# A change to a kernel

A Trainium2 kernel in raw Bass. Each change is traced through the code before it is run; then its result is given, and at the end why.

## The inputs

From the reference program:

~~~python
D_MODEL = 1024
BATCH = 1
SEQ = 512
DEPTH = 2
GRID_W = 64
CTX_LEN = 256
N_MIXERS = 4
D_FF = -(-8 * D_MODEL // (3 * 256)) * 256
DEEPNORM_ALPHA = (2 * DEPTH) ** 0.25
DEEPNORM_BETA = (8 * DEPTH) ** -0.25
LN_EPS = 1e-5
RMS_EPS = 1e-6
ROPE_BASE = 10000.0
CHUNK = 64
NEG_INF = -1e30
RET_HEADS = 4
RET_DK = D_MODEL // RET_HEADS
RET_DV = 2 * RET_DK
NA_HEADS = 16
NA_DH = D_MODEL // NA_HEADS
NA_WIN_ROWS = 8
NA_WIN_COLS = 16
NA_QBLOCK_W = 16
NA_BAND_W = NA_QBLOCK_W + NA_WIN_COLS
MLA_HEADS = 16
MLA_NOPE = 64
MLA_ROPE = 32
MLA_V = 64
MLA_Q_LORA = 512
MLA_KV_LORA = 256
MLA_QBLOCK = 128
HG_EXPAND = 128
HG_HEADS = D_MODEL // HG_EXPAND
HG_DI = D_MODEL // HG_HEADS
HG_FDIM = HG_HEADS * HG_EXPAND
DEPTH_2 = 1
HEAD_DIM = 64
SCALE = HEAD_DIM ** -0.5
NEG_INF_2 = -1e30
EPS = 1e-6
A_GROUPS = ((128, 1), (512, 4), (2048, 16))
A_HEADS_PER_GROUP = 4
A_HEADS = A_HEADS_PER_GROUP * len(A_GROUPS)
A_WIDTH = A_HEADS * HEAD_DIM
A_OUT = A_HEADS_PER_GROUP * HEAD_DIM
def setup_inputs(seed=0):
    out = dict(first_inputs(seed))
    for name, value in second_inputs(seed + 1).items():
        if name != "x":
            out[name + "_2"] = value
    return out
def setup_inputs(seed=0):
    import zlib
    import numpy as np
    out = dict(_drawn_inputs(seed))
    spreads = {}
    factors = {'ada_b': 4.115, 'na_rpb': 64.0, 'lru_ba_2': 46.386, 'lru_bx_2': 23.389}
    for name, (base, spread) in spreads.items():
        noise = np.random.default_rng([zlib.crc32(name.encode()), seed]).standard_normal(out[name].shape)
        drawn = base * np.exp(spread * noise) if base else spread * noise
        out[name] = jnp.asarray(drawn.astype(out[name].dtype))
    for name, factor in factors.items():
        out[name] = (out[name] * factor).astype(out[name].dtype)
    return out
~~~

## The kernel

This version passes the check below. Parts that the changes do not touch are left out, as marked.

~~~python
from collections import deque
from contextlib import ExitStack
import numpy as np
import concourse.bass as bass
from concourse import mybir
from concourse.alu_op_type import AluOpType as ALU
F32 = mybir.dt.float32
F32R = mybir.dt.float32r
ACT = mybir.ActivationFunctionType
AX = mybir.AxisListType.X
P = 128
D = 1024
KD = D // P
NCTX, NLAT = 256, 512
NTOK = NCTX + NLAT
CTX, LAT = 0, 1
TOKENS = {CTX: NCTX, LAT: NLAT}
START = {CTX: 0, LAT: NCTX}
BOTH, ONLY_LAT = (CTX, LAT), (LAT,)
FF = -(-8 * D // (3 * 256)) * 256
KF = FF // P
KMAX = 8
FF_CHUNKS = [(a, min(KMAX, KF - a)) for a in range(0, KF, KMAX)]
ALPHA = 4 ** 0.25
LN_EPS, RMS_EPS = 1e-5, 1e-6
NEG = -1e30
GRID = 64
ROWS = NLAT // GRID
RET_HEADS, RET_DK, RET_DV = 4, 256, 512
NA_HEADS, HEAD = 16, 64
QB, BAND, WIN = 16, 32, 16
BAND0 = [int(v) for v in np.clip(np.arange(GRID // QB) * QB - WIN // 2, 0, GRID - BAND)]
RPB_ROWS, RPB_COLS, RPB_WIDE = 15, 31, 64
REL = QB + BAND
GROUP_HEADS, DIL_GROUPS, MOBA_HEADS = 4, 3, 8
LRU_TILES = 4
ADA_REST, ADA_ALL = (2, 3, 4, 5), (0, 1, 2, 3, 4, 5)
VECS = {}
def _vec(name, n):
    VECS[name] = (sum(k for _, k in VECS.values()), n)
# ... lines 41 to 44 left out
NVEC = sum(k for _, k in VECS.values())
class Queue:
    def __init__(self, engine, sem):
        self.engine, self.sem, self.count, self.met = engine, sem, 0, {}
    def wait(self, tokens):
        for t in tokens:
            if t is None:
                continue
            if isinstance(t, list):
                self.wait(t)
                continue
            sem, value = t
            if self.met.get(id(sem), 0) < value:
                self.met[id(sem)] = value
                self.engine.wait_ge(sem, value)
    def put(self, build, *after):
        self.wait(after)
        self.count += 1
        build().then_inc(self.sem, 1)
        return self.sem, self.count
    def quiet(self, build, *after):
        self.wait(after)
        build()
    def dma(self, out, in_, slot, *after):
        self.wait(after)
        slot[1] += 16
        self.engine.dma_start(out, in_).then_inc(slot[0], 16)
        return slot[0], slot[1]
class Ring:
    def __init__(self, slots):
        self.slots, self.free, self.at = slots, [[] for _ in slots], 0
    def take(self):
        i = self.at % len(self.slots)
        assert self.free[i] is not None, "slot still in use"
        after, self.free[i] = self.free[i], None
        self.at += 1
        return i, self.slots[i], after
    def give(self, i, *tokens):
        self.free[i] = list(tokens)
class Block:
    def __init__(self, dram, key=None):
        self.dram, self.tiles, self.key = dram, dram.shape[-1] // P, key
def weight_plan(w):
    plan, trickle = [], deque()
    def start_trickle(layer, chunks):
        trickle.extend(Block(w[f"ada_{layer}"][b], (layer, b)) for c in chunks for b in range(KD * c, KD * c + KD))
    def end_trickle():
        while trickle:
            plan.append(trickle.popleft())
    def add(name, *index):
        block = w[name]
        for i in index:
            block = block[i]
        plan.append(Block(block))
        if trickle:
            plan.append(trickle.popleft())
    def ffn(name13, name2):
        for c, (f0, n) in enumerate(FF_CHUNKS):
            for f in range(f0, f0 + n):
                add(name13, f)
                add(name13, KF + f)
            for o in range(KD):
                add(f"{name2}_{c}", o)
    def ret_out(h):
        for o in range(KD):
            add("ret_out", h, o)
# ... lines 111 to 128 left out
    for pair in range(NA_HEADS // 2):
# ... lines 130 to 142 left out
    for pair in range(MOBA_HEADS // 2):
# ... lines 144 to 153 left out
def program(nc, a, w, out):
    stack = ExitStack()
    sems = []
    def sem(name):
        s = stack.enter_context(nc.semaphore(name))
        sems.append(s)
        return s
    def dma_slot(name):
        return [sem(name), 0]
    pe, act, dve, pool, sp = (Queue(engine, sem(f"done_{name}")) for name, engine in (
        ("pe", nc.tensor), ("act", nc.scalar), ("dve", nc.vector), ("pool", nc.gpsimd), ("sp", nc.sync)))
    V, S, G, T = nc.vector, nc.scalar, nc.gpsimd, nc.tensor
    class Map:
        def __init__(self, start, end):
            self.at, self.end = start, end
        def sb(self, name, shape, dt=F32):
            size = int(np.prod(shape[1:])) * mybir.dt.size(dt)
            at = (self.at + 31) // 32 * 32
            assert at + size <= self.end, f"{name}: {at + size} > {self.end}"
            self.at = at + size
            return nc.alloc_sbuf_tensor_at(name, list(shape), dt, offset=at)
    keep = Map((nc.sbuf_base + 31) // 32 * 32, nc.sbuf_usable_end)
    h_lat = keep.sb("h_lat", [P, KD, NLAT])
    x_lat = [keep.sb(f"x_lat_{s}", [P, KD, NLAT], F32R) for s in ("hi", "lo")]
    ctx_start = keep.at
    h_ctx = keep.sb("h_ctx", [P, KD, NCTX])
    x_ctx = [keep.sb(f"x_ctx_{s}", [P, KD, NCTX], F32R) for s in ("hi", "lo")]
    ctx_end = keep.at
    NRAW, NSPLIT, AHEAD = 3, 3, 2
    w_raw = keep.sb("w_raw", [P, NRAW, KMAX * P])
    w_hi = keep.sb("w_hi", [P, NSPLIT, KMAX * P], F32R)
    w_lo = keep.sb("w_lo", [P, NSPLIT, KMAX * P], F32R)
    TMPS = 2
    tmp = keep.sb("tmp", [P, TMPS, NLAT])
    total = {g: keep.sb(f"total{g}", [P, TOKENS[g]])[:, :] for g in BOTH}
# ... lines 189 to 199 left out
    banks = [stack.enter_context(nc.psum_tensor(f"bank{i}", [P, 512], F32)) for i in range(8)]
    lin = Ring(banks[0:4])
    att = Ring(banks[4:7])
    last = Ring(banks[7:8])
    def vc(name, i=0, n=1):
        c = VECS[name][0] + i
        return vec[:, c:c + n]
    def fence():
        return [(q.sem, q.count) for q in (pe, act, dve, pool) if q.count]
# ... lines 209 to 215 left out
    eps_col = {}
    for i, e in enumerate((LN_EPS, RMS_EPS)):
        eps_col[e] = small[:, i:i + 1]
        eps_set = pool.put(lambda: G.memset(eps_col[e], e))
    plan = weight_plan(w)
    h_ready = {}
    raw_sem = [dma_slot(f"loaded_w{i}") for i in range(NRAW)]
    raw_free = [[] for _ in range(NRAW)]
    raw_token, split_token, split_free = {}, {}, [[] for _ in range(NSPLIT)]
    state = {"fetched": 0, "used": 0, "split": 0, "taken": 0}
    tiles_of_split = []
    def fetch_next():
        i = state["fetched"]
        state["fetched"] += 1
        slot, block = i % NRAW, plan[i]
        if i in x_loads:
            g, dst, x = x_loads[i]
            h_ready.update({(k, g): [sp.dma(dst[:, k, :], x[:, k, :], x_sem[g])] for k in range(KD)})
        raw_token[i] = sp.dma(w_raw[:, slot, 0:block.tiles * P], block.dram, raw_sem[slot], raw_free[slot])
    def use_next():
        i = state["used"]
        state["used"] += 1
        while state["fetched"] < min(i + NRAW, len(plan)):
            fetch_next()
        raw, block = i % NRAW, plan[i]
        n = block.tiles * P
        src = w_raw[:, raw, 0:n]
        if block.key is not None and block.key[0] == "scale":
            raw_free[raw] = [first_scale_block(block.key[1], src, raw_token[i])]
            return
        if block.key is not None:
            raw_free[raw] = [modulation_block(*block.key, src, raw_token[i])]
            return
        j = state["split"]
        state["split"] += 1
        to = j % NSPLIT
        hi, lo = w_hi[:, to, 0:n], w_lo[:, to, 0:n]
        t_hi = act.put(lambda: S.activation(hi, src, ACT.Copy), raw_token[i], split_free[to])
        t_lo = dve.put(lambda: V.tensor_tensor(lo, src, hi.bitcast(F32), ALU.subtract), t_hi, split_free[to])
        raw_free[raw] = [t_lo]
        split_token[j] = t_lo
        tiles_of_split.append(block.tiles)
    def take_weights(kt):
        j = state["taken"]
        state["taken"] += 1
        while state["split"] <= j + AHEAD and state["used"] < len(plan):
            use_next()
        assert tiles_of_split[j] == kt, (j, tiles_of_split[j], kt)
        return j
    background = deque()
    def advance(works):
        while works:
            try:
                next(works[0])
                return
            except StopIteration:
                works.popleft()
    def tick(n=1):
        for _ in range(n):
            advance(background)
    def drain():
        while background:
            advance(background)
    class Split:
        def __init__(self, parts):
            self.parts, self.ready, self.read = parts, {}, []
        def ap(self, part, k, g):
            return self.parts[g][part][:, k, :]
    def linear(x, kt, groups, ticks=1):
        i = take_weights(kt)
        slot = i % NSPLIT
        taken = {g: lin.take() for g in groups}
        outs, done, steps = {}, 0, 0
        pe.wait([split_token[i]])
        for g in reversed(groups):
            index, bank, after = taken[g]
            o = bank[:, 0:TOKENS[g]]
            pe.wait([after])
            for k in range(kt):
                hi, lo = (t[:, slot, k * P:(k + 1) * P] for t in (w_hi, w_lo))
                pe.wait([x.ready[k, g]])
                pe.quiet(lambda: T.matmul(o, hi, x.ap(0, k, g), start=k == 0, stop=False))
                pe.quiet(lambda: T.matmul(o, hi, x.ap(1, k, g), start=False, stop=False))
                low = lambda: T.matmul(o, lo, x.ap(0, k, g), start=False, stop=k == kt - 1)
                if k < kt - 1:
                    pe.quiet(low)
                else:
                    token = pe.put(low)
                steps += 1
                while done < ticks * steps // (kt * len(groups)) and steps < kt * len(groups):
                    advance(background)
                    done += 1
            outs[g] = (index, o, token)
        split_free[slot] = [token]
        x.read = [token]
        tick(ticks - done)
        return [outs[g] for g in groups]
    tmp_ring = Ring([tmp[:, i, :] for i in range(TMPS)])
    def put_split(x, k, g, src, ready, cols=slice(None), view=None, src_view=None):
        hi, lo = x.ap(0, k, g), x.ap(1, k, g)
        if view is not None:
            hi, lo = view(hi), view(lo)
        t_hi = act.put(lambda: S.activation(hi, src, ACT.Copy), ready, x.read)
        t_lo = dve.put(lambda: V.tensor_tensor(lo, src, hi.bitcast(F32), ALU.subtract), t_hi, x.read)
        x.ready.setdefault((k, g), [])
        x.ready[k, g] = x.ready[k, g] + [t_lo]
        return [t_hi, t_lo]
    silu_cols = act.put(lambda: S.activation(cond_cols[:, :, :], cond_cols[:, :, :], ACT.Silu), cond_cols_loaded)
    silu_cond = act.put(lambda: S.activation(cond[:, :], cond[:, :], ACT.Silu), cond_loaded)
    mod_ready = {}
    def modulation_block(layer, b, weights, loaded):
        c = b // KD
        for g in range(2):
            t = dve.put(lambda: V.tensor_tensor_reduce(
                out=dot_out[:, :], in0=weights, in1=cond[:, g * D:(g + 1) * D], scale=1.0, scalar=0.0,
                op0=ALU.mult, op1=ALU.add, accum_out=mod[layer][:, b, g:g + 1]), loaded, silu_cond,
                state.get("dot"))
            state["dot"] = [t]
        if b % KD == KD - 1:
            finish_chunk(layer, c, mod[layer][:, KD * c:KD * c + KD, :], t)
        return t
    def finish_chunk(layer, c, src, t):
        dst = mod[layer][:, KD * c:KD * c + KD, :]
        bias = vc("ada_b", 48 * layer + KD * c, KD).unsqueeze(2).to_broadcast([P, KD, 2])
        done = dve.put(lambda: V.tensor_tensor(dst, src, bias, ALU.add), t, consts)
        if c in (1, 4):
            done = dve.put(lambda: V.tensor_scalar(dst, dst, 1.0, None, ALU.add), done)
        mod_ready[layer, c] = done
        return done
    scale_bank = {}
    def first_scale_block(b, weights, loaded):
        if b == 0:
            scale_bank["at"], scale_bank["bank"], scale_bank["free"] = att.take()
        bank = scale_bank["bank"]
        pe.wait([loaded, silu_cols, scale_bank["free"]])
        for k in range(KD):
            call = lambda: T.matmul(bank[:, 2 * b:2 * b + 2], weights[:, k * P:(k + 1) * P], cond_cols[:, k, :],
                                    start=k == 0, stop=k == KD - 1)
            if k < KD - 1:
                pe.quiet(call)
            else:
                t = pe.put(call)
        if b == KD - 1:
            att.give(scale_bank["at"], finish_chunk(0, 1, bank[:, 0:2 * KD].rearrange("p (k g) -> p k g", g=2), t))
        return t
    def need_mod(layer, c):
        while (layer, c) not in mod_ready:
            use_next()
        return mod_ready[layer, c]
    def mod_col(layer, c, k, g):
        j = 0 if g == LAT else 1
        return mod[layer][:, 8 * c + k, j:j + 1]
    PHASE, END = keep.at, keep.end // 32 * 32
    H = {CTX: h_ctx, LAT: h_lat}
    X = Split({CTX: x_ctx, LAT: x_lat})
    def to_x(k, g, src, t):
        X.ready[k, g] = []
        return put_split(X, k, g, src, t)
    def one_apart(n, begin, end):
        begun = begin(0)
        for k in range(n):
            after = begin(k + 1) if k + 1 < n else None
            end(k, begun)
            begun = after
    def modulate(layer, c, groups):
        shift, scale = need_mod(layer, c), need_mod(layer, c + 1)
        for g in groups:
            def begin(k):
                ti, t_ap, after = tmp_ring.take()
                x, h = t_ap[:, 0:TOKENS[g]], H[g][:, k, :]
                t = dve.put(lambda: V.tensor_scalar(x, h, mod_col(layer, c + 1, k, g), mod_col(layer, c, k, g),
                                                    ALU.mult, ALU.add), after, h_ready[k, g], shift, scale)
                h_ready[k, g] = [pool.put(lambda: G.tensor_scalar(h, h, ALPHA, 1.0, ALU.mult, ALU.mult), t)]
                return ti, x, t
            def end(k, begun):
                ti, x, t = begun
                tmp_ring.give(ti, *to_x(k, g, x, t))
            one_apart(KD, begin, end)
    def add_gated(layer, c, o, groups, outs, sum_up=False):
        gate_ready = need_mod(layer, c)
        for (i, bank, t), g in zip(outs, groups):
            h = H[g][:, o, :]
            t2 = dve.put(lambda: V.scalar_tensor_tensor(h, bank, mod_col(layer, c, o, g), h, ALU.mult, ALU.add),
                         t, h_ready[o, g], gate_ready)
            h_ready[o, g] = [t2]
            lin.give(i, t2)
            if sum_up and o:
                before = H[g][:, 0, :] if o == 1 else total[g]
                total_ready[g] = [pool.put(lambda: G.tensor_tensor(total[g], before, h, ALU.add), t2, total_ready[g])]
    total_ready = {g: [] for g in BOTH}
    def open_sums(g):
        i, bank, free = att.take()
        return dict(i=i, bank=bank[:, 0:TOKENS[g]], free=free, g=g)
    def add_squares(sums, k, src, ready, last_k, later=False):
        close_sums(sums)
        ti, t_ap, after = tmp_ring.take()
        sq = t_ap[:, 0:TOKENS[sums["g"]]]
        t = act.put(lambda: S.activation(sq, src, ACT.Square), ready, after)
        def product():
            sums["token"] = pe.put(lambda: T.matmul(sums["bank"], ones_mean[:, :], sq, start=k == 0, stop=k == last_k),
                                   t, sums["free"], ones_set)
            tmp_ring.give(ti, sums["token"])
        sums["pending"] = product
        if not later:
            close_sums(sums)
    def close_sums(sums):
        if sums.get("pending"):
            sums.pop("pending")()
    def rstd_rows(sums, scale, eps, rows, rows_free):
        close_sums(sums)
        t = act.put(lambda: S.activation(rows, sums["bank"], ACT.Sqrt, bias=eps, scale=scale), sums["token"], rows_free, eps_set)
        att.give(sums["i"], t)
        return dve.put(lambda: V.reciprocal(rows, rows), t)
    norm_vec_used = [[]]
    def layer_norm(which, groups, layer=None, c=None):
        gain, shift_ln = vc("ln_g", which * KD, KD), vc("ln_b", which * KD, KD)
        vec_ready = consts
        if layer is not None:
            shift, scale = need_mod(layer, c), need_mod(layer, c + 1)
            for x, src in ((4, gain), (5, shift_ln)):
                vec_ready = dve.put(lambda: V.tensor_scalar(norm_vec[:, x, :], src, ALPHA, None, ALU.mult), norm_vec_used[0])
            for g in groups:
                col = 0 if g == LAT else 1
                a_, b_ = (mod[layer][:, KD * (c + x):KD * (c + x + 1), col] for x in (1, 0))
                G_, B_ = norm_vec[:, 2 * g, :], norm_vec[:, 2 * g + 1, :]
                dve.put(lambda: V.tensor_tensor(G_, gain, a_, ALU.mult), scale, norm_vec_used[0])
                t = dve.put(lambda: V.tensor_tensor(B_, shift_ln, a_, ALU.mult), scale, norm_vec_used[0])
                vec_ready = dve.put(lambda: V.tensor_tensor(B_, B_, b_, ALU.add), t, shift)
        stats = {}
        for g in reversed(groups):
            n = TOKENS[g]
            i, bank, free = att.take()
            t = pe.put(lambda: T.matmul(bank[:, 0:n], ones_mean[:, :], total[g], start=True, stop=True),
                       free, ones_set, total_ready[g])
            stats[g] = sums = open_sums(g)
            for k in range(KD):
                h = H[g][:, k, :]
                t_c = dve.put(lambda: V.tensor_tensor(h, h, bank[:, 0:n], ALU.subtract), t, h_ready[k, g])
                add_squares(sums, k, h, t_c, KD - 1)
            att.give(i, t_c)
            sums["mean_read"] = t
        for g in reversed(groups):
            n, sums, rows = TOKENS[g], stats[g], total[g]
            t_rows = rstd_rows(sums, 1.0, eps_col[LN_EPS], rows, sums["mean_read"])
            def begin(k):
                h = H[g][:, k, :]
                t_n = dve.put(lambda: V.tensor_tensor(h, h, rows, ALU.mult), t_rows)
                total_ready[g] = [t_n]
                if layer is None:
                    h_ready[k, g] = [pool.put(lambda: G.tensor_scalar(h, h, gain[:, k:k + 1], shift_ln[:, k:k + 1],
                                                                      ALU.mult, ALU.add), t_n)]
                    return
                ti, t_ap, after = tmp_ring.take()
                x = t_ap[:, 0:n]
                t_x = act.put(lambda: S.activation(x, h, ACT.Identity, bias=norm_vec[:, 2 * g + 1, k:k + 1],
                                                   scale=norm_vec[:, 2 * g, k:k + 1]), t_n, after, vec_ready)
                h_ready[k, g] = [pool.put(lambda: G.tensor_scalar(h, h, norm_vec[:, 4, k:k + 1], norm_vec[:, 5, k:k + 1],
                                                                  ALU.mult, ALU.add), t_x, vec_ready)]
                norm_vec_used[0] = [t_x, h_ready[k, g]]
                return ti, x, t_x
            def end(k, begun):
                if begun:
                    ti, x, t_x = begun
                    tmp_ring.give(ti, *to_x(k, g, x, t_x))
            one_apart(KD, begin, end)
    def rms_norm(sums, gain, finish):
        rows = total[LAT]
        t_rows = rstd_rows(sums, 1.0, eps_col[RMS_EPS], rows, total_ready[LAT])
        def begin(k):
            ti, t_ap, free = tmp_ring.take()
            x = t_ap[:, 0:NLAT]
            t = dve.put(lambda: V.scalar_tensor_tensor(x, H[LAT][:, k, :], vc(gain, k), rows, ALU.mult, ALU.mult),
                        t_rows, free, h_ready[k, LAT])
            total_ready[LAT] = [t]
            return ti, x, t
        def end(k, begun):
            ti, x, t = begun
            tmp_ring.give(ti, *finish(k, x, t))
        one_apart(KD, begin, end)
    def ffn(name, groups, prev, add):
        m = Map(PHASE, END)
        hid = Split({g: [m.sb(f"{name}_hid{g}{s}", [P, KMAX, TOKENS[g]], F32R) for s in ("hi", "lo")] for g in groups})
        silu = Ring([m.sb(f"{name}_silu{i}", [P, NTOK]) for i in range(2)])
        hid.read = prev
        silu.free = [prev, prev]
        for f0, nf in FF_CHUNKS:
            for j in range(nf):
                si, s_ap, free = silu.take()
                t_silu = {}
                for (i, bank, t), g in zip(linear(X, KD, groups), groups):
                    cols = slice(START[g], START[g] + TOKENS[g])
                    t_silu[g] = act.put(lambda bank=bank, cols=cols, s_ap=s_ap: S.activation(s_ap[:, cols], bank, ACT.Silu), t, free)
                    lin.give(i, t_silu[g])
                ended = []
                for (i, bank, t), g in zip(linear(X, KD, groups), groups):
                    cols = slice(START[g], START[g] + TOKENS[g])
                    t2 = dve.put(lambda bank=bank, cols=cols, s_ap=s_ap: V.tensor_tensor(s_ap[:, cols], bank, s_ap[:, cols], ALU.mult), t, t_silu[g])
                    lin.give(i, t2)
                    hid.ready[j, g] = []
                    ended += put_split(hid, j, g, s_ap[:, cols], t2)
                silu.give(si, *ended)
            for o in range(KD):
                add(o, linear(hid, nf, groups), f0 + nf == KF)
    m = Map(PHASE, END)
    ret_q = m.sb("ret_q", [P, 2, NTOK])
    ret_k = m.sb("ret_k", [P, 2, NTOK])
    ret_vt = m.sb("ret_vt", [P, NTOK])
    ret_v = m.sb("ret_v", [P, NTOK // P, RET_DV])
    y_hi = {g: m.sb(f"ret_y_hi{g}", [P, 4, TOKENS[g]], F32R) for g in BOTH}
    y_at = m.at
    y_lo = {g: m.sb(f"ret_y_lo{g}", [P, 4, TOKENS[g]], F32R) for g in BOTH}
    over = Map(y_at, m.at)
    gate = {g: over.sb(f"ret_gate{g}", [P, 4, TOKENS[g]]) for g in BOTH}
    scores = m.sb("ret_scores", [P, NTOK // P, NLAT])
    scores_ctx = m.sb("ret_scores_ctx", [P, NCTX // P, NCTX])
    WIDE = NLAT + 3 * P
# ... lines 532 to 536 left out
    rope_sem = dma_slot("loaded_rope")
    for dst, src in zip(rope, (a["cos"], a["sin"])):
        rope_loaded = pool.dma(dst[:, :], src, rope_sem)
    dist_sem = dma_slot("loaded_dist")
# ... lines 541 to 546 left out
    near_ready, near_used = [None], [None]
    def decay_tables(h):
        near_ready[0] = []
        half = WIDE // 2
        for c0 in (0, half):
            i0, d_ap, f0 = tmp_ring.take()
            i1, e_ap, f1 = tmp_ring.take()
            d, e1, e2 = d_ap[:, 0:half], e_ap[:, 0:half], near[:, c0:c0 + half]
            t0 = pool.dma(d, w["dist"][:, c0:c0 + half], dist_sem, f0)
            yield
            t = dve.put(lambda: V.tensor_scalar(e1, d, 0.0, None, ALU.max), t0, f1)
            t = act.put(lambda: S.activation(e1, e1, ACT.Exp, scale=log_gamma[:, h:h + 1]), t, lg_ready)
            t_f = pool.put(lambda: G.affine_select(out=e1, in_=e1, compare_op=ALU.is_ge, fill=0.0,
                                                   base=c0 - 3 * P, pattern=[[1, half]], channel_multiplier=-1), t)
            t = dve.put(lambda: V.tensor_scalar(e2, d, 0.0, None, ALU.min), t0, near_used[0])
            t = act.put(lambda: S.activation(e2, e2, ACT.Exp, scale=neg_lg[:, 4 + h:5 + h]), t, lg_ready)
            t_b = pool.put(lambda: G.affine_select(out=e2, in_=e2, compare_op=ALU.is_ge, fill=0.0,
                                                   base=3 * P - c0, pattern=[[-1, half]], channel_multiplier=1), t)
            n = min(half, NLAT + P - c0)
            fo = far[:, c0:c0 + n]
            t_fo = act.put(lambda: S.activation(fo, d[:, 0:n], ACT.Exp, bias=far_bias[:, h:h + 1],
                                                scale=log_gamma[:, h:h + 1]), t0, lg_ready, near_used[0])
            yield
            t_n = dve.put(lambda: V.tensor_tensor(e2, e2, e1, ALU.add), t_f, t_b)
            t_e = act.put(lambda: S.activation(e1[:, 0:n], d[:, 0:n], ACT.Exp, bias=far_bias[:, 4 + h:5 + h],
                                               scale=neg_lg[:, 4 + h:5 + h]), t_n)
            yield
            t_far = dve.put(lambda: V.tensor_tensor(fo, fo, e1[:, 0:n], ALU.add), t_fo, t_e)
            near_ready[0] += [t_n, t_far]
            tmp_ring.give(i0, t_e)
            tmp_ring.give(i1, t_far)
    for _ in decay_tables(0):
        pass
    need_mod(0, 0), need_mod(0, 1)
    for g in (LAT, CTX):
        use_next()
        modulate(0, 0, (g,))
    ret = {"q": {}, "k": {}, "v": [], "gate": {}, "s_read": [], "qk_read": [], "v_read": [], "y_read": [],
           "s_ready": {}, "vt_read": [], "sq_read": []}
    Y = Split({g: [y_hi[g], y_lo[g]] for g in BOTH})
    def ret_project_qk(h):
        for name, dst in (("q", ret_q), ("k", ret_k)):
            for half in range(2):
                outs = linear(X, KD, BOTH, 5)
                i, bank, t = outs[0]
                ret[name][half, CTX] = [act.put(lambda bank=bank, half=half, dst=dst: S.activation(
                    dst[:, half, 0:NCTX], bank, ACT.Copy), t, ret["qk_read"])]
                lin.give(i, *ret[name][half, CTX])
                i, bank, t = outs[1]
                lat = slice(NCTX, NTOK)
                if half == 0:
                    t1 = act.put(lambda bank=bank, dst=dst: S.activation(dst[:, 0, lat], bank, ACT.Copy), t, ret["qk_read"])
                    lin.give(i, t1)
                    continue
                i0, t_ap, free = tmp_ring.take()
                i1, u_ap, free1 = tmp_ring.take()
                x1, x2, p1, p2 = dst[:, 0, lat], dst[:, 1, lat], t_ap[:, 0:NLAT], u_ap[:, 0:NLAT]
                ta = dve.put(lambda bank=bank, p1=p1: V.tensor_tensor(p1, bank, rope[1][:, :], ALU.mult), t, free, rope_loaded)
                tb = dve.put(lambda bank=bank, x2=x2: V.tensor_tensor(x2, bank, rope[0][:, :], ALU.mult), t, ret["qk_read"])
                lin.give(i, tb)
                tc = pool.put(lambda x1=x1, p2=p2: G.tensor_tensor(p2, x1, rope[1][:, :], ALU.mult), t1, free1, rope_loaded)
                td = pool.put(lambda x1=x1: G.tensor_tensor(x1, x1, rope[0][:, :], ALU.mult), tc)
                te = dve.put(lambda x2=x2, p2=p2: V.tensor_tensor(x2, x2, p2, ALU.add), tb, tc)
                tf = dve.put(lambda x1=x1, p1=p1: V.tensor_tensor(x1, x1, p1, ALU.subtract), td, ta)
                tmp_ring.give(i0, tf)
                tmp_ring.give(i1, te)
                ret[name][0, LAT], ret[name][1, LAT] = [tf], [te]
    def ret_v_tiles(j, ts):
        ret["vt_read"] = []
        for s0, ns in ((2, 4), (0, 2)):
            i, bank, free = att.take()
            for s in range(ns):
                cols = slice((s0 + s) * P, (s0 + s + 1) * P)
                t = pe.put(lambda: T.transpose(bank[:, s * P:(s + 1) * P], ret_vt[:, cols], ident[:, :]), ts, free, consts)
            t2 = dve.put(lambda: V.tensor_copy(
                ret_v[:, s0:s0 + ns, j * P:(j + 1) * P], bank[:, 0:ns * P].rearrange("p (s c) -> p s c", c=P)), t, ret["v_read"])
# ... lines 623 to 668 left out
    def ret_readout():
        for g in (LAT, CTX):
# ... lines 671 to 702 left out
            yield
    def ret_out(sum_up=False):
        for o in range(KD):
            add_gated(0, 2, o, BOTH, linear(Y, 4, BOTH), sum_up)
        ret["y_read"] = Y.read
# ... lines 708 to 794 left out
    na_y = Split({LAT: [m.sb(f"na_y_{s}", [P, KD, NLAT], F32R) for s in ("hi", "lo")]})
# ... lines 796 to 806 left out
    na_y.read = prev
# ... lines 808 to 811 left out
    rpb_dram = nc.dram_tensor("rpb_padded", [NA_HEADS * RPB_ROWS, RPB_WIDE], F32)
    half_rows = NA_HEADS * RPB_ROWS // 2
    pad = tmp[0:half_rows, 0, 0:2 * RPB_WIDE].rearrange("p (a c) -> p a c", a=2)
    ti, _, free = tmp_ring.take()
    if ti != 0:
        tmp_ring.give(ti, *free)
        ti, _, free = tmp_ring.take()
# ... lines 819 to 823 left out
    rpb_copies = nc.dram_tensor("rpb_copies", [QB, rpb_size], F32)
    copy_sem = dma_slot("copied_rpb")
    rpb_stored = pool.dma(rpb_copies.ap(), bass.AP(rpb_dram.ap().tensor, 0, [[0, QB], [1, rpb_size]]), copy_sem, rpb_stored)
    BAND_START = [BAND0[n] - QB * n + QB for n in range(4)]
    VARIANT = [0, 1, 1, 2]
    grid = lambda ap: ap.rearrange("p (r c) -> p r c", c=GRID)
    vt_read = [prev]
    def na_head_bias(head):
        ri, rel, rfree = na_rel.take()
        for r in range(ROWS):
            src = bass.AP(rpb_copies.ap().tensor, (head * RPB_ROWS + 7 - r) * RPB_WIDE + 15,
                          [[rpb_size - 1, QB], [RPB_WIDE, ROWS], [1, REL]])
            t = pool.dma(rel[r * QB:(r + 1) * QB, :, :], src, rel_sem[ri], rfree, rpb_stored)
        bi, bias, bfree = na_bias.take()
        ts = []
        for v, n in enumerate((0, 1, 3)):
            b0 = BAND_START[n]
            ts.append(pool.put(lambda v=v, b0=b0: G.tensor_tensor(
                bias[:, v, :].rearrange("p (r c) -> p r c", c=BAND), rel[:, :, b0:b0 + BAND],
                na_mask[:, v:v + 1, :].to_broadcast([P, ROWS, BAND]), ALU.add), t, bfree, mask_loaded))
        na_rel.give(ri, *ts)
        return bi, bias, ts
    plain = lambda ap: ap
    def na_pair(pair):
        qi, q, qfree = na_q.take()
        (i, bank, t), = linear(X, KD, ONLY_LAT, 4)
        tq = act.put(lambda: S.activation(q[:, :].rearrange("p (n r c) -> p r n c", r=ROWS, c=QB),
                                          bank.rearrange("p (r n c) -> p r n c", r=ROWS, c=QB),
                                          ACT.Copy, scale=HEAD ** -0.5), t, qfree)
        lin.give(i, tq)
        ki, kk, kfree = na_k.take()
        tk = []
        for (i, bank, t), g in zip(linear(X, KD, BOTH, 4), BOTH):
            tk.append(act.put(lambda bank=bank, g=g: S.activation(kk[:, START[g]:START[g] + TOKENS[g]], bank, ACT.Copy), t, kfree))
            lin.give(i, tk[-1])
        vi, vv, vfree = na_v.take()
        tv = []
        for (i, bank, t), g in zip(linear(X, KD, BOTH, 4), BOTH):
            dst = na_vt[:, START[g]:START[g] + TOKENS[g]]
            if g == LAT:
                dst, bank = dst.rearrange("p (c r) -> p r c", r=ROWS), grid(bank)
            tv.append(act.put(lambda: S.activation(dst, bank, ACT.Copy), t, vt_read[0]))
            lin.give(i, tv[-1])
        tiles = [na_vt[:, s * P:(s + 1) * P] for s in range(2)]
        for n in range(4):
            for u in range(2):
                c0 = NCTX + ROWS * (BAND0[n] + QB * u)
                tiles.append(na_vt[:, c0:c0 + P])
        v_ready = []
        for c0 in range(0, 10, 4):
            nt = min(4, 10 - c0)
            i, bank, free = att.take()
            for c in range(nt):
                t = pe.put(lambda c=c, c0=c0, bank=bank: T.transpose(bank[:, c * P:(c + 1) * P], tiles[c0 + c], ident[:, :]), tv, free)
            t2 = dve.put(lambda c0=c0, nt=nt, bank=bank: V.tensor_copy(vv[:, c0:c0 + nt, :], bank[:, 0:nt * P].rearrange("p (s c) -> p s c", c=P)), t, vfree)
            att.give(i, t2)
            v_ready.append(t2)
        vt_read[0] = [t]
        jobs = []
        drain()
        biases = [na_head_bias(2 * pair + e) for e in range(2)]
        for n in range(4):
            for e in range(2):
                rows = slice(64 * e, 64 * e + 64)
                bi, bias, b_ready = biases[e]
                lhsT = q[rows, n * P:(n + 1) * P]
                keys = grid(kk[rows, NCTX:NTOK])[:, :, BAND0[n]:BAND0[n] + BAND]
                def bias_read(ts, n=n, bi=bi):
                    if n == 3:
                        na_bias.give(bi, *ts)
                def finish(bank, t, n=n):
                    view = lambda ap: grid(ap)[:, :, QB * n:QB * n + QB]
                    return put_split(na_y, pair, LAT, bank.rearrange("p (r c) -> p r c", c=QB), t, view=view)
                def done(t, n=n):
                    if n == 3:
                        na_q.give(qi, t)
                        na_k.give(ki, t)
                        na_v.give(vi, t)
# ... lines 902 to 909 left out
    for pair in range(NA_HEADS // 2):
# ... lines 911 to 917 left out
    PATTERNS = (("w", 0, 4, 1024), ("d4", 4, 4, 256), ("d16", 8, 4, 256), ("c", 12, 8, 640))
# ... lines 919 to 921 left out
    def relative_bias():
        table_loaded = pool.dma(table[:, :], a["table"], table_sem)
        for name, h0, nh, width in PATTERNS:
            by_distance = nc.dram_tensor(f"toeplitz_{name}", [nh, width], F32)
            for c0 in range(0, width, NLAT):
# ... lines 927 to 938 left out
                tmp_ring.give(pi, t)
                pool.wait([stored])
                tmp_ring.give(qi, stored)
                yield
            copies = nc.dram_tensor(f"toeplitz_copies_{name}", [P, nh * width], F32)
# ... lines 944 to 951 left out
    sums = open_sums(LAT)
# ... lines 953 to 957 left out
    o_a = Split({LAT: [m.sb(f"o_a_{s}", [P, 2, NLAT], F32R) for s in ("hi", "lo")]})
    o_b = Split({LAT: [m.sb(f"o_b_{s}", [P, 4, NLAT], F32R) for s in ("hi", "lo")]})
    o_c = Split({LAT: [m.sb(f"o_c_{s}", [P, 4, NLAT], F32R) for s in ("hi", "lo")]})
    for x in (o_a, o_b, o_c):
        x.read = prev
    merge_start = m.at
    DIL_KEYS = NLAT + 2 * P
# ... lines 965 to 978 left out
    def diagonals(name, head, width, base, step, cols):
        copies, pitch = toep[name]
        return bass.AP(copies.ap().tensor, head * width + base, [[pitch + step, P], [1, cols]])
    bias_sem = [dma_slot(f"loaded_dil_bias{i}") for i in range(2)]
    def dil_head_bias(j):
        bi, bias, free = dil_bias.take()
        pool.dma(bias[:, 0:U0W], diagonals("w", j, 1024, 508, -4, U0W), bias_sem[bi], free, toep["copied"])
        pool.dma(bias[:, U0W:U0W + P], diagonals("d4", j, 256, 127, -1, P), bias_sem[bi])
        t = pool.dma(bias[:, U0W + P:U0W + 2 * P], diagonals("d16", j, 256, 127, -1, P), bias_sem[bi])
        return bi, bias, [t]
    dil = {"read": [prev], "vt": [prev]}
    by4 = lambda ap: ap.rearrange("p (i r) -> p r i", r=4)
    def v_tiles(dst, sources, ready, free_v):
        ts = []
        for c0 in range(0, len(sources), 4):
            nt = min(4, len(sources) - c0)
            i, bank, free = att.take()
            for c in range(nt):
                t = pe.put(lambda c=c, c0=c0, bank=bank: T.transpose(bank[:, c * P:(c + 1) * P], sources[c0 + c], ident[:, :]), ready, free)
            t2 = dve.put(lambda c0=c0, nt=nt, bank=bank: V.tensor_copy(dst(c0, nt), bank[:, 0:nt * P].rearrange("p (s c) -> p s c", c=P)), t, free_v)
            att.give(i, t2)
            ts.append(t2)
        return ts, t
    def dilated_pair(jp):
        ready = []
# ... lines 1004 to 1015 left out
            ts, t = v_tiles(lambda c0, nt, g=g: dil_v[:, 4 * g + c0:4 * g + c0 + nt, :], src, tv, dil["read"])
# ... lines 1017 to 1021 left out
        for r in range(4):
            for e in range(2):
                rows = slice(64 * e, 64 * e + 64)
                bi, bias, b_ready = biases[e]
                def bias_read(ts, r=r, bi=bi):
                    if r == 3:
                        dil_bias.give(bi, *ts)
                def finish(bank, t, r=r):
                    return put_split(o_a, jp, LAT, bank, t, view=lambda ap: by4(ap)[:, r, :])
                def done(t, r=r):
                    if r == 3:
                        dil["read"] = [t]
# ... lines 1034 to 1043 left out
    for which, name in enumerate(("lru_wa", "lru_wx")):
# ... lines 1045 to 1067 left out
        (i, bank, t), = linear(X, KD, ONLY_LAT, 4)
# ... lines 1069 to 1081 left out
        for which, (dst, b) in enumerate(((r, "lru_ba"), (ig, "lru_bx"))):
# ... lines 1083 to 1119 left out
    mb_sem = [dma_slot(f"loaded_moba_bias{i}") for i in range(2)]
    def moba_pair(pair):
        (i, bank, t), = linear(X, KD, ONLY_LAT, 4)
        qi, q, free = mq.take()
# ... lines 1124 to 1141 left out
        for n in range(4):
            for e in range(2):
                rows = slice(64 * e, 64 * e + 64)
                bi, bias, b_ready = biases[e]
                def bias_read(ts, n=n, bi=bi):
                    if n == 3:
                        mb.give(bi, *ts)
                def finish(bank, t, n=n):
                    return put_split(o_c, pair, LAT, bank, t, view=lambda ap: ap[:, n * P:(n + 1) * P])
                def done(t, n=n):
                    if n == 3:
                        mq.give(qi, t)
                        mk.give(ki, t)
                        mv.give(vi, t)
# ... lines 1156 to 1161 left out
    for pair in range(MOBA_HEADS // 2):
# ... lines 1163 to 1166 left out
    merged = Split({LAT: [m.sb(f"merged_{s}", [P, KD, NLAT], F32R) for s in ("hi", "lo")]})
    merged.read = prev
# ... lines 1169 to 1173 left out
    for o in range(KD):
        si, mixed, sfree = sum_r.take()
        t_sum = None
        for branch, (x, kt) in enumerate(((o_a, 2), (o_b, 4), (o_c, 4))):
# ... lines 1178 to 1189 left out
        sum_r.give(si, *put_split(merged, o, LAT, mixed[:, :], t_sum))
    def add_plain(o, outs, sums):
        (i, bank, t), = outs
        h = H[LAT][:, o, :]
        t2 = dve.put(lambda: V.tensor_tensor(h, bank, h, ALU.add), t, h_ready[o, LAT])
        h_ready[o, LAT] = [t2]
        lin.give(i, t2)
        if sums:
            add_squares(sums, o, h, t2, KD - 1, later=True)
    sums = open_sums(LAT)
# ... lines 1200 to 1203 left out
    sums = open_sums(LAT)
    ffn("ffn2", ONLY_LAT, prev, lambda o, outs, end: add_plain(o, outs, sums if end else None))
    out_sem = dma_slot("stored_out")
    def store(k, ap, t):
        end = sp.dma(out[:, k, :], ap, out_sem, t)
        sp.wait([end])
        return [end]
    rms_norm(sums, "g_final", store)
    assert state["used"] == len(plan) and state["taken"] == state["split"]
    stack.close()
def _blocks(m):
    K, N = m.shape
    return np.ascontiguousarray(m.reshape(K // P, P, N // P, P).transpose(2, 1, 0, 3)).reshape(N // P, P, K)
def _cols(v):
    return np.ascontiguousarray(v.reshape(-1, P).T)
def _buckets(dist):
    d = np.maximum(dist, 0)
    df = np.maximum(d, 1).astype(np.float32)
    large = 16 + (np.log(df / np.float32(16)) / np.float32(np.log(2048 / 16)) * np.float32(16)).astype(np.int32)
    return np.where(d < 16, d, np.minimum(large, 31))
def _one_hot(dist, valid, width):
    hot = np.zeros((33, width), np.float32)
    row = np.where(valid, _buckets(dist), 32)
    hot[row, np.arange(len(dist))] = 1.0
    hot[32, len(dist):] = 1.0
    return hot
# ... lines 1230 to 1255 left out
def kernel(**inputs):
# ... lines 1257 to 1267 left out
        for c, (f0, k) in enumerate(FF_CHUNKS):
# ... lines 1269 to 1287 left out
    for which, group in enumerate((acts, wts)):
        for name, array in group.items():
            arrays[f"in_{name}"] = array
            aps[which][name] = nc.dram_tensor(f"in_{name}", list(array.shape), mybir.dt.from_np(array.dtype),
                                              kind="ExternalInput").ap()
    out = nc.dram_tensor("out_t", [P, KD, NLAT], F32, kind="ExternalOutput")
# ... lines 1294 to 1297 left out
~~~

## The check

Each version is built for the chip and then run in the instruction-level simulator with its race detector on. The run must end, and the outputs must be finite and agree with the reference within bounds. A version can fail by a data race, a semaphore race, a deadlock, NaN or inf, wrong values, a read of memory that it has not written, or a refusal by the build. The simulator fills memory that was never written with NaN and refuses most reads of bytes that still belong to an earlier tile. The race detector takes semaphore waits and drains, with what follows from them, as order. Queue order serves between TensorE's matmuls and transposes, except in the row-tile case below; on another engine it does not order a compute instruction's write after an earlier compute instruction's read, whatever the distance. It also counts as data races, when nothing orders them, two engines on one PSUM bank and 32-partition quadrant, reads included; two matmuls from different row tiles of one tiling mode into one bank and quadrant; and two Pool instructions in which different Q7 cores both read or both write the same 16 partitions, the cores being counted from each operand's start partition. A wait on an engine's compute instruction covers its earlier compute instructions. Most reads of SBUF or PSUM bytes last written under another tensor's name are refused, padding included.

## Change 1, to the kernel above

~~~diff
--- before.py
+++ after.py
@@ -281,35 +281,43 @@
             self.parts, self.ready, self.read = parts, {}, []
         def ap(self, part, k, g):
             return self.parts[g][part][:, k, :]
+    def multiply(x, kt, i, g, ticks):
+        slot = i % NSPLIT
+        index, bank, after = lin.take()
+        o = bank[:, 0:TOKENS[g]]
+        pe.wait([split_token[i], after])
+        done = 0
+        for k in range(kt):
+            hi, lo = (t[:, slot, k * P:(k + 1) * P] for t in (w_hi, w_lo))
+            pe.wait([x.ready[k, g]])
+            pe.quiet(lambda: T.matmul(o, hi, x.ap(0, k, g), start=k == 0, stop=False))
+            pe.quiet(lambda: T.matmul(o, hi, x.ap(1, k, g), start=False, stop=False))
+            low = lambda: T.matmul(o, lo, x.ap(0, k, g), start=False, stop=k == kt - 1)
+            if k < kt - 1:
+                pe.quiet(low)
+            else:
+                token = pe.put(low)
+            while done < ticks * (k + 1) // kt:
+                advance(background)
+                done += 1
+        split_free[slot] = [token]
+        x.read = [token]
+        return index, o, token
     def linear(x, kt, groups, ticks=1):
         i = take_weights(kt)
-        slot = i % NSPLIT
-        taken = {g: lin.take() for g in groups}
-        outs, done, steps = {}, 0, 0
-        pe.wait([split_token[i]])
-        for g in reversed(groups):
-            index, bank, after = taken[g]
-            o = bank[:, 0:TOKENS[g]]
-            pe.wait([after])
-            for k in range(kt):
-                hi, lo = (t[:, slot, k * P:(k + 1) * P] for t in (w_hi, w_lo))
-                pe.wait([x.ready[k, g]])
-                pe.quiet(lambda: T.matmul(o, hi, x.ap(0, k, g), start=k == 0, stop=False))
-                pe.quiet(lambda: T.matmul(o, hi, x.ap(1, k, g), start=False, stop=False))
-                low = lambda: T.matmul(o, lo, x.ap(0, k, g), start=False, stop=k == kt - 1)
-                if k < kt - 1:
-                    pe.quiet(low)
-                else:
-                    token = pe.put(low)
-                steps += 1
-                while done < ticks * steps // (kt * len(groups)) and steps < kt * len(groups):
-                    advance(background)
-                    done += 1
-            outs[g] = (index, o, token)
-        split_free[slot] = [token]
-        x.read = [token]
-        tick(ticks - done)
+        outs, left = {}, ticks
+        for n, g in enumerate(reversed(groups)):
+            share = left if n == len(groups) - 1 else ticks * 2 // 3
+            left -= share
+            outs[g] = multiply(x, kt, i, g, share)
         return [outs[g] for g in groups]
+    def linear_pair(x, kt, context_late, ticks=1):
+        if not context_late:
+            return linear(x, kt, BOTH, ticks), linear(x, kt, BOTH, ticks)
+        blocks = [take_weights(kt), take_weights(kt)]
+        lat = [multiply(x, kt, i, LAT, 6) for i in blocks]
+        drain()
+        return [[multiply(x, kt, i, CTX, 0), o] for i, o in zip(blocks, lat)]
     tmp_ring = Ring([tmp[:, i, :] for i in range(TMPS)])
     def put_split(x, k, g, src, ready, cols=slice(None), view=None, src_view=None):
         hi, lo = x.ap(0, k, g), x.ap(1, k, g)
@@ -377,20 +385,24 @@
             after = begin(k + 1) if k + 1 < n else None
             end(k, begun)
             begun = after
-    def modulate(layer, c, groups):
+            if k % 2:
+                yield
+    def at_once(pieces):
+        for _ in pieces:
+            pass
+    def modulate(layer, c, g):
         shift, scale = need_mod(layer, c), need_mod(layer, c + 1)
-        for g in groups:
-            def begin(k):
-                ti, t_ap, after = tmp_ring.take()
-                x, h = t_ap[:, 0:TOKENS[g]], H[g][:, k, :]
-                t = dve.put(lambda: V.tensor_scalar(x, h, mod_col(layer, c + 1, k, g), mod_col(layer, c, k, g),
-                                                    ALU.mult, ALU.add), after, h_ready[k, g], shift, scale)
-                h_ready[k, g] = [pool.put(lambda: G.tensor_scalar(h, h, ALPHA, 1.0, ALU.mult, ALU.mult), t)]
-                return ti, x, t
-            def end(k, begun):
-                ti, x, t = begun
-                tmp_ring.give(ti, *to_x(k, g, x, t))
-            one_apart(KD, begin, end)
+        def begin(k):
+            ti, t_ap, after = tmp_ring.take()
+            x, h = t_ap[:, 0:TOKENS[g]], H[g][:, k, :]
+            t = dve.put(lambda: V.tensor_scalar(x, h, mod_col(layer, c + 1, k, g), mod_col(layer, c, k, g),
+                                                ALU.mult, ALU.add), after, h_ready[k, g], shift, scale)
+            h_ready[k, g] = [pool.put(lambda: G.tensor_scalar(h, h, ALPHA, 1.0, ALU.mult, ALU.mult), t)]
+            return ti, x, t
+        def end(k, begun):
+            ti, x, t = begun
+            tmp_ring.give(ti, *to_x(k, g, x, t))
+        yield from one_apart(KD, begin, end)
     def add_gated(layer, c, o, groups, outs, sum_up=False):
         gate_ready = need_mod(layer, c)
         for (i, bank, t), g in zip(outs, groups):
@@ -441,22 +453,21 @@
                 dve.put(lambda: V.tensor_tensor(G_, gain, a_, ALU.mult), scale, norm_vec_used[0])
                 t = dve.put(lambda: V.tensor_tensor(B_, shift_ln, a_, ALU.mult), scale, norm_vec_used[0])
                 vec_ready = dve.put(lambda: V.tensor_tensor(B_, B_, b_, ALU.add), t, shift)
-        stats = {}
-        for g in reversed(groups):
-            n = TOKENS[g]
+        def normalise(g):
+            n, rows = TOKENS[g], total[g]
             i, bank, free = att.take()
             t = pe.put(lambda: T.matmul(bank[:, 0:n], ones_mean[:, :], total[g], start=True, stop=True),
                        free, ones_set, total_ready[g])
-            stats[g] = sums = open_sums(g)
+            sums = open_sums(g)
             for k in range(KD):
                 h = H[g][:, k, :]
                 t_c = dve.put(lambda: V.tensor_tensor(h, h, bank[:, 0:n], ALU.subtract), t, h_ready[k, g])
                 add_squares(sums, k, h, t_c, KD - 1)
+                if k % 2:
+                    yield
             att.give(i, t_c)
-            sums["mean_read"] = t
-        for g in reversed(groups):
-            n, sums, rows = TOKENS[g], stats[g], total[g]
-            t_rows = rstd_rows(sums, 1.0, eps_col[LN_EPS], rows, sums["mean_read"])
+            t_rows = rstd_rows(sums, 1.0, eps_col[LN_EPS], rows, t)
+            yield
             def begin(k):
                 h = H[g][:, k, :]
                 t_n = dve.put(lambda: V.tensor_tensor(h, h, rows, ALU.mult), t_rows)
@@ -477,7 +488,10 @@
                 if begun:
                     ti, x, t_x = begun
                     tmp_ring.give(ti, *to_x(k, g, x, t_x))
-            one_apart(KD, begin, end)
+            yield from one_apart(KD, begin, end)
+        at_once(normalise(LAT))
+        if CTX in groups:
+            background.append(normalise(CTX))
     def rms_norm(sums, gain, finish):
         rows = total[LAT]
         t_rows = rstd_rows(sums, 1.0, eps_col[RMS_EPS], rows, total_ready[LAT])
@@ -491,7 +505,7 @@
         def end(k, begun):
             ti, x, t = begun
             tmp_ring.give(ti, *finish(k, x, t))
-        one_apart(KD, begin, end)
+        at_once(one_apart(KD, begin, end))
     def ffn(name, groups, prev, add):
         m = Map(PHASE, END)
         hid = Split({g: [m.sb(f"{name}_hid{g}{s}", [P, KMAX, TOKENS[g]], F32R) for s in ("hi", "lo")] for g in groups})
@@ -502,12 +516,14 @@
             for j in range(nf):
                 si, s_ap, free = silu.take()
                 t_silu = {}
-                for (i, bank, t), g in zip(linear(X, KD, groups), groups):
+                late = f0 + j == 0 and CTX in groups
+                products = linear_pair(X, KD, True) if late else (linear(X, KD, groups), None)
+                for (i, bank, t), g in zip(products[0], groups):
                     cols = slice(START[g], START[g] + TOKENS[g])
                     t_silu[g] = act.put(lambda bank=bank, cols=cols, s_ap=s_ap: S.activation(s_ap[:, cols], bank, ACT.Silu), t, free)
                     lin.give(i, t_silu[g])
                 ended = []
-                for (i, bank, t), g in zip(linear(X, KD, groups), groups):
+                for (i, bank, t), g in zip(products[1] or linear(X, KD, groups), groups):
                     cols = slice(START[g], START[g] + TOKENS[g])
                     t2 = dve.put(lambda bank=bank, cols=cols, s_ap=s_ap: V.tensor_tensor(s_ap[:, cols], bank, s_ap[:, cols], ALU.mult), t, t_silu[g])
                     lin.give(i, t2)
@@ -575,19 +591,19 @@
             near_ready[0] += [t_n, t_far]
             tmp_ring.give(i0, t_e)
             tmp_ring.give(i1, t_far)
-    for _ in decay_tables(0):
-        pass
+    at_once(decay_tables(0))
     need_mod(0, 0), need_mod(0, 1)
-    for g in (LAT, CTX):
-        use_next()
-        modulate(0, 0, (g,))
+    use_next()
+    at_once(modulate(0, 0, LAT))
+    background.append(modulate(0, 0, CTX))
     ret = {"q": {}, "k": {}, "v": [], "gate": {}, "s_read": [], "qk_read": [], "v_read": [], "y_read": [],
            "s_ready": {}, "vt_read": [], "sq_read": []}
     Y = Split({g: [y_hi[g], y_lo[g]] for g in BOTH})
     def ret_project_qk(h):
         for name, dst in (("q", ret_q), ("k", ret_k)):
+            pair = linear_pair(X, KD, h == 0 and name == "q", 5)
             for half in range(2):
-                outs = linear(X, KD, BOTH, 5)
+                outs = pair[half]
                 i, bank, t = outs[0]
                 ret[name][half, CTX] = [act.put(lambda bank=bank, half=half, dst=dst: S.activation(
                     dst[:, half, 0:NCTX], bank, ACT.Copy), t, ret["qk_read"])]
@@ -853,12 +869,13 @@
         lin.give(i, tq)
         ki, kk, kfree = na_k.take()
         tk = []
-        for (i, bank, t), g in zip(linear(X, KD, BOTH, 4), BOTH):
+        k_outs, v_outs = linear_pair(X, KD, pair == 0, 4)
+        for (i, bank, t), g in zip(k_outs, BOTH):
             tk.append(act.put(lambda bank=bank, g=g: S.activation(kk[:, START[g]:START[g] + TOKENS[g]], bank, ACT.Copy), t, kfree))
             lin.give(i, tk[-1])
         vi, vv, vfree = na_v.take()
         tv = []
-        for (i, bank, t), g in zip(linear(X, KD, BOTH, 4), BOTH):
+        for (i, bank, t), g in zip(v_outs, BOTH):
             dst = na_vt[:, START[g]:START[g] + TOKENS[g]]
             if g == LAT:
                 dst, bank = dst.rearrange("p (c r) -> p r c", r=ROWS), grid(bank)
~~~

### Trace

1. The hunks, in order.
 - `multiply`: one block times one token group. It touches weight slot `i % NSPLIT`, one `lin` bank, `x.ready`, `split_free` and `x.read`, and advances the background.
 - `linear`: now a loop over `multiply`, with ticks shared out 2/3 to the first group.
 - `linear_pair`: two blocks at once. If `context_late`, both LAT products come first, then `drain()`, then both CTX products.
 - `one_apart`: a generator that yields after odd k. `at_once` runs a generator out. `modulate` takes one group.
 - `layer_norm`: `normalise(g)` is a generator. LAT runs at once and CTX goes on `background`. It touches `att` banks, `tmp`, `total`, `norm_vec` and `h`.
 - `rms_norm`: wrapped in `at_once`.
 - `ffn`: the first j uses `linear_pair` when CTX is present.
 - Start-up: one `use_next()`, LAT modulated at once, CTX in the background.
 - `ret_project_qk` and `na_pair`: `linear_pair` for q/k halves and for K/V.

2. `multiply` and `linear` alone. For `linear(X, 8, BOTH, 5)`, the LAT share is 5*2//3 = 3 and CTX gets 2. At kt = 8, k = 0 gives 3*1//8 = 0 and k = 7 gives 3, so every tick is spent. The LAT pass takes a `lin` slot and then the CTX pass takes one. `split_free[slot]` is written after each pass, ending on the CTX token. That token is later on PE, and a wait on it covers the earlier LAT matmuls. For this route the weight slot is protected exactly until its last reader.

3. Could a tick at k = 7 overwrite the slot before `split_free[slot]` is set? A background piece would have to call `use_next` to write weights. `modulate` calls `need_mod`, but `need_mod(0, 0), need_mod(0, 1)` ran earlier, so the key is present and no block is used. `normalise` calls none, since `need_mod` sits in the outer function. These printed pieces do not touch the weight slots.

4. PSUM banks in `linear_pair`. The late route calls `lin.take()` four times: LAT, LAT, CTX, CTX. `lin = Ring(banks[0:4])` has four slots. In `na_pair` the q bank is given back by `lin.give(i, tq)` before K/V. In `ret_project_qk` each outs entry is given before the next name. The non-late route also holds four at most. The assertion `self.free[i] is not None` holds, and background statistics use `att` banks 4-6, away from these accumulation groups.

5. Weight blocks in `linear_pair`, late: `blocks = [take_weights(kt), take_weights(kt)]`. The constants are `NRAW, NSPLIT, AHEAD = 3, 3, 2`, which the diff does not alter. By hand at the first use, h = 0 and name "q":
 - First call: j = 0, and `while state["split"] <= j + AHEAD` runs until split = 3. Blocks 0, 1, 2 lie in slots 0, 1, 2.
 - Second call: j = 1, and the condition is split <= 3. With split = 3 it holds, so `use_next()` runs until one more weight block is split, number 3. There `to = j % NSPLIT` = 3 % 3 = 0.
 - Slot 0 holds block 0, whose matmuls have not been emitted. `t_hi = act.put(... S.activation(hi, src, ACT.Copy), raw_token[i], split_free[to])` waits on `split_free[0]`, which is still `[]`.

6. Does something else order this write against block 0's reads? `multiply(x, kt, 0, LAT, 6)` has `slot = 0` and `pe.wait([split_token[0], after])`. `split_token[0]` is the DVE count of block 0's lo subtraction, earlier than block 3's. Next comes `pe.wait([x.ready[k, g]])`, DVE tokens of the LAT modulation, which `at_once(modulate(0, 0, LAT))` emitted before `linear_pair`. `after` for the first `lin` slot is `[]`. No PE wait reaches block 3's ACT or DVE instruction before the first LAT matmul. In the other direction, ACT waits only for the raw DMA of block 3, whose slot is freed by splits and modulation blocks and not by this matmul. `raw_free` of such blocks is a DVE token. So ACT's write of `w_hi[:, 0, :]` and TensorE's read of it are unordered. DVE's write of `w_lo` slot 0 is likewise unordered with the third matmul.

7. Was this covered before? In the old `linear`, the call for block 1 came after block 0's matmuls and after `split_free[slot] = [token]`, so block 3's split waited for them. The new order takes the second block before that token exists. The left-out lines of `weight_plan` decide which modulation blocks lie between weight blocks, but not that block 3 is split by the second call; `state["used"] < len(plan)` is true this early in the plan.

8. The consequence past LAT: after `drain()`, `multiply(x, kt, 0, CTX, 0)` waits on `x.ready[k, CTX]`, DVE tokens of a modulation emitted after block 3's subtraction. Those waits place the CTX reads after the overwrite, so slot 0 gives block 3's weights there. The CTX q half is then computed from other weights, which also makes values wrong. The same holds at `pair == 0` in `na_pair` and at the first ffn j: block n+3 lands in slot n % 3.

9. Scratch slots. `one_apart` yields with `begun` holding a taken `tmp` slot. Could foreground `tmp_ring.take()` assert? In `ret_project_qk` the takes come after `linear_pair` returned, and `drain()` had run by then. In `na_pair`, q uses no tmp and the drain comes inside the K/V pair. No clash there.

10. `normalise(CTX)`: the mean bank and the sums bank take two of the three `att` slots. `rstd_rows(..., t)` waits for the PE mean read of `total[g]` before it overwrites the rows, and `sums["token"]` covers it as well. `norm_vec` is written before both groups. The writes of X ctx wait on `x.read`. The start-up load of `h_ctx` depends on `x_loads`, which is left out; `h_ready[k, g]` is looked up only when the background piece runs, after further fetches.

11. Weighing. The unordered pair in steps 5 and 6 exists on every schedule, because it follows from missing waits, and it comes at the first q product, before any output exists. The wrong CTX weights of step 8 would show only at the comparison. Neither makes a cycle of waits: block 3's split waits on nothing from block 0. The forecast is a data race between the ACT/DVE write of weight slot 0 and the TensorE read of it, with wrong values behind it.

Verdict before the run: it fails with a data race (chance of passing: 3 in 100).

### Result

The version failed with a data race.

~~~text
RaceCondition: Single-core race (core 0)
WRITE(w_hi_56) without proper synchronization with prior op READ(w_hi_56) which is PE instruction #66, but this WRITE is only synchronized with PE instructions through #64.
Prior Instruction I-444 :  PE Matmult out=[dt.float32@bank0_set:[[512, 128], [1, 512]]] in=[dt.float32r@x_lat_lo_51_set:[[4096, 128], [1, 512]], dt.float32r@w_hi_56_set:[[3072, 128], [1, 128]]] start_tensor_calc=False stop_tensor_calc=False tile_size=(128, 128) tile_position=(0, 0) 
Current Instruction I-438 : ACT Activation wait:S[loaded_w1]>=128 out=[dt.float32r@w_hi_56_set:[[3072, 128], [1, 1024]]] in=[dt.float32@w_raw_55_set+1024:[[3072, 128], [1, 1024]], 0, 1, 0] func=ActivationFunctionType.Copy  update:S[done_act]++1
~~~

## Trying a fix

Steps 5 and 6 found it: I-438 is ACT's split into w_hi_56 slot 0, ordered only through PE #64; I-444, PE #66, still reads that slot. The second take must split nothing further. A shorter lookahead there mends all three callers without a fourth slot's SBUF.

~~~diff
--- before.py
+++ after.py
@@ -256,8 +256,8 @@
         split_token[j] = t_lo
         tiles_of_split.append(block.tiles)
-    def take_weights(kt):
+    def take_weights(kt, ahead=AHEAD):
         j = state["taken"]
         state["taken"] += 1
-        while state["split"] <= j + AHEAD and state["used"] < len(plan):
+        while state["split"] <= j + ahead and state["used"] < len(plan):
             use_next()
         assert tiles_of_split[j] == kt, (j, tiles_of_split[j], kt)
@@ -315,5 +315,5 @@
         if not context_late:
             return linear(x, kt, BOTH, ticks), linear(x, kt, BOTH, ticks)
-        blocks = [take_weights(kt), take_weights(kt)]
+        blocks = [take_weights(kt), take_weights(kt, AHEAD - 1)]
         lat = [multiply(x, kt, i, LAT, 6) for i in blocks]
         drain()
~~~

With lookahead 1 the second take stops at three split blocks, one per slot. Blocks n+3 and n+4 are split at the next take, after both CTX products have set split_free. No space is added. The remaining risk is the background work: scratch or att slots held across a yield, or a left-out piece that splits weights. The printed generators do neither harmfully, so passing is likely. Chance of passing: 83 in 100.

The patched version passed the check.

The run bears out the forecast: the data race is gone and no fault hidden behind it appeared in the simulator; the patched version was not run on a chip. The patch cures the fault, since the later splits find recorded `split_free` tokens, and it keeps the late context products. It gives up one block of split lookahead during each late pair. A larger `NSPLIT` would be another place to mend, if space allows.

## Why change 1 failed

The rule is the code's own: a slot write must be ordered after the slot's last read. The old `linear` recorded `split_free[slot] = [token]` before the next take. The Trainium skill's architecture overview calls unsynced access by independent engines a real hazard. A chip is harmed too: block 0's CTX products wait for DVE tokens later than block 3's split, so they read block 3's weights.

The trace in hindsight. The verdict was right, and steps 5 and 6 decided it.

Step 6 does not mention that ACT is already ordered behind earlier TensorE work, likely the 8 × 8 matmuls of `first_scale_block` through the raw slots. That order stops short of block 0's second matmul, so the conclusion stands.

Step 9 is too broad where it says of `ret_project_qk` that `drain()` had run by then: `linear_pair` drains only when `context_late` is true, which there is h = 0 and name "q". In `na_pair` likewise, the drain comes inside the K/V pair only at `pair == 0`; at the other pairs the printed `drain()` follows the V tiles.

Step 8's wrong CTX weights follow from the code, but the failing run stopped at the race and did not show them; the patched version splits block 3 later and does not have them. The passing run also leaves the bank, scratch and background doubts of steps 4, 9 and 10 without a fault under this check. Step 10's `x_loads` rested on left-out lines.

To carry over. When a change takes several ring entries before emitting the reads of the first, count how far the prefetch in each take runs against the slot count, and check that the free token it waits for is already that of the slot's last reader, and not an empty list or an older token.
